# A change to a kernel

A Trainium2 kernel in Tile. Each change is traced through the code before it is run; then its result is given, and at the end why.

## The inputs

From the reference program:

~~~python
D_MODEL = 2048
BATCH = 1
SEQ = 256
DEPTH = 1
GDN_HEADS = D_MODEL // 256
GDN_HEAD_DIM = 128
GDN_WIDTH = GDN_HEADS * GDN_HEAD_DIM
CONV_WIDTH = 4
CHUNK = 64
DSA_HEADS = D_MODEL // 256
DSA_HEAD_DIM = 128
DSA_WIDTH = DSA_HEADS * DSA_HEAD_DIM
IDX_HEADS = D_MODEL // 256
IDX_HEAD_DIM = 64
TOPK_MAX = 256
Q_BLOCK = 128
REL_BUCKETS = 32
REL_MAX_DIST = 128
D_FF = -(-8 * D_MODEL // (3 * 256)) * 256
DEEPNORM_ALPHA = (2 * DEPTH) ** 0.25
DEEPNORM_BETA = (8 * DEPTH) ** -0.25
LN_EPS = 1e-5
RMS_EPS = 1e-6
SPLIT_SIZES = (
    3 * GDN_WIDTH,
    GDN_HEADS,
    GDN_HEADS,
    GDN_WIDTH,
    DSA_WIDTH, DSA_WIDTH, DSA_WIDTH,
    IDX_HEADS * IDX_HEAD_DIM,
    IDX_HEAD_DIM,
    IDX_HEADS,
    D_MODEL,
    D_MODEL,
)
D_IN = sum(SPLIT_SIZES)
kernel_name = 'hybrid_gdn_dsa_deepnorm_block'
_drawn_inputs = setup_inputs
def setup_inputs(seed: int = 0) -> dict:
    key = jax.random.key(seed)
    ks = jax.random.split(key, 16)
    f32 = jnp.float32
    def nrm(k, shape, scale):
        return jax.random.normal(k, shape, f32) * scale
    x = nrm(ks[0], (BATCH, SEQ, D_MODEL), 1.0)
    rel_bias = nrm(ks[1], (REL_BUCKETS, DSA_HEADS), 0.5)
    w_in = nrm(ks[2], (DEPTH, D_MODEL, D_IN), D_MODEL ** -0.5)
    conv_w = nrm(ks[3], (DEPTH, CONV_WIDTH, 3 * GDN_WIDTH), CONV_WIDTH ** -0.5)
    a_log = jnp.log(jax.random.uniform(ks[4], (DEPTH, GDN_HEADS), f32, 1.0, 16.0))
    dt = jnp.exp(jax.random.uniform(ks[5], (DEPTH, GDN_HEADS), f32, math.log(1e-3), math.log(1e-1)))
    dt_bias = dt + jnp.log(-jnp.expm1(-dt))
    gdn_norm_w = 1.0 + nrm(ks[6], (DEPTH, GDN_HEAD_DIM), 0.02)
    w_branch_a = nrm(ks[7], (DEPTH, GDN_WIDTH, D_MODEL), GDN_WIDTH ** -0.5)
    w_branch_b = nrm(ks[8], (DEPTH, DSA_WIDTH, D_MODEL), DSA_WIDTH ** -0.5)
    w_out = nrm(ks[9], (DEPTH, D_MODEL, D_MODEL), DEEPNORM_BETA * D_MODEL ** -0.5)
    ln1_g = 1.0 + nrm(ks[10], (DEPTH, D_MODEL), 0.02)
    ln1_b = nrm(ks[11], (DEPTH, D_MODEL), 0.02)
    w_ffn_in = nrm(ks[12], (DEPTH, D_MODEL, 2 * D_FF), D_MODEL ** -0.5)
    w_ffn_out = nrm(ks[13], (DEPTH, D_FF, D_MODEL), DEEPNORM_BETA * D_FF ** -0.5)
    ln2_g = 1.0 + nrm(ks[14], (DEPTH, D_MODEL), 0.02)
    ln2_b = nrm(ks[15], (DEPTH, D_MODEL), 0.02)
    return {'x': x, 'rel_bias': rel_bias, 'w_in': w_in, 'conv_w': conv_w, 'a_log': a_log,
            'dt_bias': dt_bias, 'gdn_norm_w': gdn_norm_w, 'w_branch_a': w_branch_a,
            'w_branch_b': w_branch_b, 'w_out': w_out, 'ln1_g': ln1_g, 'ln1_b': ln1_b,
            'w_ffn_in': w_ffn_in, 'w_ffn_out': w_ffn_out, 'ln2_g': ln2_g, 'ln2_b': ln2_b}
def setup_inputs(seed=0):
    import zlib
    import numpy as np
    out = dict(_drawn_inputs(seed))
    spreads = {}
    factors = {'gdn_norm_w': 23.3,
     'ln1_g': 2.751,
     'ln1_b': 2.789,
     'ln2_g': 21.509,
     'ln2_b': 21.274,
     'rel_bias': 6.121}
    for name, (base, spread) in spreads.items():
        noise = np.random.default_rng([zlib.crc32(name.encode()), seed]).standard_normal(out[name].shape)
        drawn = base * np.exp(spread * noise) if base else spread * noise
        out[name] = __import__('jax').numpy.asarray(drawn.astype(out[name].dtype))
    for name, factor in factors.items():
        out[name] = (out[name] * factor).astype(out[name].dtype)
    return out
~~~

## The kernel

This version passes the check below. Parts that the changes do not touch are left out, as marked.

~~~python
import math
from contextlib import ExitStack
import concourse.bass as bass
import concourse.tile as tile
from concourse import mybir
from concourse._compat import with_exitstack
F32 = mybir.dt.float32
F32R = mybir.dt.float32r
U32 = mybir.dt.uint32
AF = mybir.ActivationFunctionType
OP = mybir.AluOpType
AX = mybir.AxisListType
PSUM = bass.MemoryType.PSUM
DRAM = bass.MemoryType.DRAM
P = 128
S = 256
D = 2048
KT = D // P
H = 8
NTB = S // P
D_FF = 5632
FT = D_FF // P
ALPHA = 2.0 ** 0.25
LN_EPS = 1e-5
RMS_EPS = 1e-6
HD_SCALE = 128 ** -0.5
BIG = 1e30
TAKEN = -3e38
TOPK = 64
LEAD = 70
LN1_AHEAD = ((20, 20, 20), (38, 32, 22))
X1T_WAIT = (4, 5)
INV_WAIT = 6
VT_WAIT = 6
N_WARM = 9
C_ID, C_TRI, C_ONE, C_M1, C_M2, C_M3, C_LV, C_SH = 0, 128, 256, 384, 512, 640, 768, 960
C_N = 1088
@with_exitstack
def block_kernel(ctx: ExitStack, tc: tile.TileContext, xT, x, cpack, onehot, relb, convw, alog, dtb, gnw,
                 ws, wws, win, wba, wbb, wo, wfi, wfg, wfo, ln1g, ln1b, ln2g, ln2b, out):
    nc = tc.nc
    cst = ctx.enter_context(tc.tile_pool(name="cst", bufs=1, side="left"))
    wp = ctx.enter_context(tc.tile_pool(name="wp", bufs=4, side="left"))
    sm = ctx.enter_context(tc.tile_pool(name="sm", bufs=1, side="left"))
    acc = ctx.enter_context(tc.tile_pool(name="acc", bufs=4, space=PSUM))
    aux = ctx.enter_context(tc.tile_pool(name="aux", bufs=4, space=PSUM))
    dr = ctx.enter_context(tc.tile_pool(name="dr", bufs=1, space=DRAM))
    def ps_aux():
        return aux.tile([P, 512], F32, name="aux", tag="aux")
    def ps_acc():
        return acc.tile([P, 512], F32, name="acc", tag="acc")
    ident = cst.tile([P, P], F32, name="ident")
    ctx.enter_context(tc.manual_schedule(engines={mybir.EngineType.PE, mybir.EngineType.SP}))
    def chunk(src, pool=None, lead=LEAD):
        n = src.shape[1]
        pool = pool or wp
        with tc.high_priority(offset=lead):
            raw = wp.tile([P, n], F32, name="raw", tag="raw")
            nc.sync.dma_start(raw, src)
            hi = pool.tile([P, n], F32R, name="hi", tag="hi")
            nc.scalar.copy(hi, raw)
            lo = pool.tile([P, n], F32R, name="lo", tag="lo")
            nc.vector.tensor_sub(lo, raw, hi.bitcast(F32))
        return hi, lo
    chains = []
    done = {}
    clock = [0]
    def start(gen):
        chains.append([gen, clock[0]])
    def tick():
        clock[0] += 1
        for ch in list(chains):
            wait = ch[1]
            if isinstance(wait, str):
                if wait not in done or done[wait] >= clock[0]:
                    continue
            elif wait > clock[0]:
                continue
            try:
                n = next(ch[0])
            except StopIteration:
                chains.remove(ch)
                continue
            ch[1] = n if isinstance(n, str) else clock[0] + n
    def event(name):
        done[name] = clock[0]
    def finish():
        while chains:
            tick()
    def ws_mm(pss, hi, lo, k0, kn, rh, rl, ncol):
        per = hi.shape[1] // (ncol * P)
        hv = hi.rearrange("p (k c) -> p k c", k=per)
        lv = lo.rearrange("p (k c) -> p k c", k=per)
        for kk in range(per):
            k = k0 + kk
            for c in range(ncol):
                o = pss[c // 2][:, (c % 2) * S:(c % 2 + 1) * S]
                wh = hv[:, kk, c * P:(c + 1) * P]
                wl = lv[:, kk, c * P:(c + 1) * P]
                nc.tensor.matmul(o, wh, rh[:, k, :], start=(k == 0 and c % 2 == 0), stop=False,
                                 skip_group_check=True)
                nc.tensor.matmul(o, wh, rl[:, k, :], start=False, stop=False, skip_group_check=True)
                nc.tensor.matmul(o, wl, rh[:, k, :], start=False, stop=(k == kn - 1),
                                 skip_group_check=True)
    def group_ws(srcs):
        pss = [ps_acc(), ps_acc()]
        for ci, src in enumerate(srcs):
            hi, lo = chunk(src)
            hv = hi.rearrange("p (k c) -> p k c", k=4)
            lv = lo.rearrange("p (k c) -> p k c", k=4)
            for kk in range(4):
                k = 4 * ci + kk
                cs = [slice(c * P, (c + 1) * P) for c in range(2)]
                for c in range(2):
                    nc.tensor.matmul(pss[c], hv[:, kk, cs[c]], X2[k // 4][:, k % 4], start=(k == 0), stop=False,
                                     skip_group_check=True)
                for c in range(2):
                    nc.tensor.matmul(pss[c][:, :S], lv[:, kk, cs[c]], xh[:, k, :], start=False, stop=(k == KT - 1),
                                     skip_group_check=True)
            tick()
        return pss
    def join(dst, ps):
        t = p1.tile([P, S], F32, name="half2", tag="half2", bufs=2)
        nc.scalar.copy(t, ps[:, S:])
        nc.vector.tensor_add(dst, ps[:, :S], t)
    def xs_mm(ps, hi, lo, ci, n, lh, ll, tb):
        hv = hi.rearrange("p (k c) -> p k c", k=2)
        lv = lo.rearrange("p (k c) -> p k c", k=2)
        for kk in range(2):
            k = 2 * ci + kk
            xh = lh[:, k, tb * P:(tb + 1) * P]
            xl = ll[:, k, tb * P:(tb + 1) * P]
            nc.tensor.matmul(ps, xh, hv[:, kk], start=(k == 0), stop=False)
            nc.tensor.matmul(ps, xh, lv[:, kk], start=False, stop=False)
            nc.tensor.matmul(ps, xl, hv[:, kk], start=False, stop=(k == 2 * n - 1))
    def block_xs(srcs, lh, ll):
        pss = [ps_acc(), ps_acc()]
        for ci, src in enumerate(srcs):
            hi, lo = chunk(src)
            for tb in range(NTB):
                xs_mm(pss[tb], hi, lo, ci, len(srcs), lh, ll, tb)
            tick()
        return pss
    def block_xs_stag(srcs, lh, ll, extra, after):
        pss = [ps_acc(), ps_acc()]
        n = len(srcs)
        held = []
        for ci, src in enumerate(srcs):
            hi, lo = chunk(src, extra if n - 8 <= ci < n - 4 else None)
            xs_mm(pss[0], hi, lo, ci, n, lh, ll, 0)
            if ci < n - 8:
                xs_mm(pss[1], hi, lo, ci, n, lh, ll, 1)
            else:
                held.append((ci, hi, lo))
            tick()
        after(0, pss[0])
        for ci, hi, lo in held:
            xs_mm(pss[1], hi, lo, ci, n, lh, ll, 1)
            tick()
        after(1, pss[1])
    def split(hi, lo, src):
        nc.scalar.copy(hi, src)
        nc.vector.tensor_sub(lo, src, hi.bitcast(F32))
    def bc(ap, shape):
        return ap.to_broadcast(shape)
    padp = ctx.enter_context(tc.tile_pool(name="padp", bufs=1, side="right"))
    pad = padp.tile([P, 24], F32, name="pad")
    nc.vector.memset(pad, 0.0)
    pads = sm.tile([P, 16], F32, name="pads")
    nc.vector.memset(pads, 0.0)
    xs_ = ExitStack()
    xpool = xs_.enter_context(tc.tile_pool(name="xp", bufs=1, side="right"))
    X2 = [xpool.tile([P, KT // 4, 2, S], F32R, name=f"X2_{i}") for i in range(4)]
    XH = [t[:, :, 0] for t in X2]
    XL = [t[:, :, 1] for t in X2]
    class KV:
        def __init__(self, tiles):
            self.t = tiles
        def __getitem__(self, idx):
            p, k, r = idx
            return self.t[k // 4][p, k % 4, r]
    xh, xl = KV(XH), KV(XL)
    ph1 = ExitStack()
    p1 = ph1.enter_context(tc.tile_pool(name="p1", bufs=1, side="left"))
    def T(name, shape, dtype=F32):
        return p1.tile(shape, dtype, name=name)
# ... lines 187 to 208 left out
    def C(o, n=P, p=P):
        return cp[:p, o - P:o - P + n]
    def t16(name):
        return T(name, [P, NTB, H])
    bidx = [0]
    def w_in_block():
        b = bidx[0]
        bidx[0] += 1
        return [win[b, i] for i in range(8)]
    gidx = [0]
    def groups(chain, ev, *args):
        for c in (0, 2):
            b = gidx[0]
            gidx[0] += 1
            start(chain(c, group_ws([wws[b, k] for k in range(4)]), ev if c else None, *args))
    def join_chain(c, pss, ev, dst, free=None):
        if free:
            yield free
        for i, ps in enumerate(pss):
            join(dst[:, c + i], ps)
        if ev:
            event(ev)
    def need(*names):
        for n in names:
            assert n in done, n
    xraw = [s_vT, s_rv.rearrange("p a h d -> p (a h) d").rearrange("p (k two) d -> p k (two d)", two=2)]
    wsr = s_mn.rearrange("p a h d -> p (a h d)")
    wsh = oh_.rearrange("p h t -> p (h t)")
    wsl = ol_.rearrange("p h t -> p (h t)")
    warm = sm.tile([P, 1], F32, name="warm")
    nc.vector.memset(warm, 0.0)
    nc.scalar.copy(warm, warm)
    nc.vector.memset(s_bm[:, 0], 0.0)
    a = ps_aux()
    for _ in range(N_WARM):
        nc.tensor.matmul(a[:, :P], s_bm[:, 0, :P], s_bm[:, 0, P:], start=True, stop=True)
    pk = ps_aux()
    pss = [ps_acc(), ps_acc()]
    srcs = w_in_block()
    for i in range(8):
        k0 = 2 * i
        parts = [srcs[i]] if i > 2 else [srcs[i][:, :512], srcs[i][:, 512:]]
        for j, src in enumerate(parts):
            k, n = k0 + j, 2 // len(parts)
            xr = xraw[k // 8][:, k % 8:k % 8 + n, :]
            nc.sync.dma_start(xr, xT[:, k:k + n, :])
            split(XH[k // 4][:, k % 4:k % 4 + n], XL[k // 4][:, k % 4:k % 4 + n], xr)
            hi, lo = chunk(src, lead=0)
            ws_mm(pss, hi, lo, k0 + j, KT, xh, xl, 4)
        if i % 2:
            ww = slice((i - 1) * 256, (i + 1) * 256)
            nc.sync.dma_start(wsr[:, ww], ws[i // 2])
            split(wsh[:, ww], wsl[:, ww], wsr[:, ww])
            ws_mm([pk], wsh[:, ww], wsl[:, ww], k0 - 2, KT, xh, xl, 1)
        if i == 5:
            nc.sync.dma_start(ident, cpack[:, C_ID:C_ID + P])
            nc.sync.dma_start(cp, cpack[:, P:])
            for dst, src in ((cw, convw), (alog_t, alog), (dtb_t, dtb), (oneh[:32, :384], onehot),
                             (oneh[:32, 384:392], relb), (gnw_t, gnw)):
                nc.sync.dma_start(dst, src)
    smT = T("smT", [P, S])
    nc.scalar.copy(smT, pk[:, :S])
    kiT = T("kiT", [P, S])
    smt = T("smt", [P, NTB, 24])
    tab = T("tab", [H, 384])
    d_tab = dr.tile([16, H, 384], F32, name="d_tab")
# ... lines 275 to 277 left out
    half = t16("half")
    nc.gpsimd.memset(half, -0.5)
    def rsqrt(dst, src, n):
        nc.gpsimd.tensor_tensor(dst, src, n, op=OP.pow)
    def taps(y, src, c):
        nc.scalar.activation(y, src, AF.Copy, scale=cw[:, c, 3:4])
        for j in (1, 2, 3):
            nc.vector.scalar_tensor_tensor(y[:, j:], src[:, :S - j], cw[:, c, 3 - j:4 - j], y[:, j:],
                                           op0=OP.mult, op1=OP.add)
    def conv_first(dst, pss):
        for i in range(4):
            taps(dst[:, i, :], pss[i // 2][:, (i % 2) * S:(i % 2 + 1) * S], 8 + i)
        nc.scalar.activation(dst[:, 0:4], dst[:, 0:4], AF.Silu)
    def conv_chain(c, pss, ev, dst, c0):
        pres = []
        for ps in pss:
            pre = p1.tile([P, S], F32, name="pre", tag="pre", bufs=2)
            join(pre, ps)
            pres.append(pre)
        yield 1
        for i, pre in enumerate(pres):
            taps(dst[:, c + i, :], pre, c0 + c + i)
        yield 1
# ... lines 301 to 303 left out
    def v4(a):
        return a.rearrange("p (h j) -> p h j", h=4)
    def quad(fn):
        a = ps_aux()
        for i in range(4):
            fn(a[:, i * P:(i + 1) * P], i)
        return a
    def gates_chain():
        yield 1
        a = ps_aux()
        nc.tensor.matmul(a[:, :S], C(C_SH, P, 64), smT[0:64, :], start=True, stop=True)
        nc.vector.tensor_copy(kiT, a[:, :S])
        a = ps_aux()
        for tb in range(NTB):
            nc.tensor.transpose(a[:, tb * 24:(tb + 1) * 24], smT[64:88, tb * P:(tb + 1) * P], ident[64:88, 64:88])
        nc.vector.tensor_copy(smt.rearrange("p a b -> p (a b)"), a[:, :48])
        a = ps_aux()
        nc.tensor.matmul(a[:H, :384], oneh[:32, 384:392], oneh[:32, :384], start=True, stop=True)
        nc.scalar.copy(tab, a[:H, :384])
# ... lines 323 to 359 left out
        for tb in range(NTB):
# ... lines 361 to 372 left out
    def sumsq_q(h0):
        sq = s_ak.rearrange("p (h t) -> p h t", h=4)
        nc.scalar.activation(sq, s_qT[:, h0:h0 + 4], AF.Square)
        yield 3
        for tb in range(NTB):
            a = quad(lambda o, i: nc.tensor.transpose(o, sq[:, i, tb * P:(tb + 1) * P], ident))
            nc.vector.tensor_reduce(ssq[:, tb, h0:h0 + 4, None], v4(a), axis=AX.X, op=OP.add)
    rk2, rk, nb, nbe, rkb = t16("rk2"), t16("rk"), t16("nb"), t16("nbe"), t16("rkb")
    rq2, rq, fo = t16("rq2"), t16("rq"), t16("fo")
    d_m = dr.tile([4, NTB * H, 32, 32], F32, name="d_m")
    d_x = dr.tile([4, NTB * H, 32, 32], F32, name="d_x")
    def merge(b):
        n = P // (2 * b)
        hi = (64, P) if n == 1 else (0, P)
# ... lines 387 to 437 left out
        for tb in range(NTB):
            for hh in range(2):
                def gram(o, i):
                    kk = s_kT[:, hh * 4 + i, tb * P:(tb + 1) * P]
                    nc.tensor.matmul(o, kk, kk, start=True, stop=True)
# ... lines 443 to 504 left out
        for tb in range(NTB):
# ... lines 506 to 517 left out
    def heads4(fn):
        for hh in range(2):
            a = quad(lambda o, i: fn(o, hh * 4 + i))
            yield v4(a), slice(hh * 4, hh * 4 + 4)
    def mm1(o, l, r):
        nc.tensor.matmul(o, l, r, start=True, stop=True)
    def value_chain():
# ... lines 525 to 534 left out
        for a, hs in heads4(lambda o, h: nc.tensor.transpose(o, s_kT[:, h, 0:P], ident)):
            nc.vector.tensor_mul(kdec[:, hs], a, bc(kd[:, hs, None], [P, 4, P]))
        for a, hs in heads4(lambda o, h: mm1(o, s_u[:, h, :], s_rv[:, 0, h, :])):
            nc.scalar.copy(vn[:, 0, hs], a)
        yield 2
        for a, hs in heads4(lambda o, h: mm1(o, kdec[:, h, :], vn[:, 0, h, :])):
            nc.scalar.copy(st[:, hs], a)
        yield 1
        for a, hs in heads4(lambda o, h: mm1(o, s_in[:, 0, h, :], vn[:, 0, h, :])):
            nc.scalar.copy(so[:, 0, hs], a)
        yield 1
        for a, hs in heads4(lambda o, h: mm1(o, s_kT[:, h, P:], st[:, h, :])):
# ... lines 547 to 551 left out
        for a, hs in heads4(lambda o, h: mm1(o, s_qT[:, h, P:], st[:, h, :])):
            nc.vector.tensor_mul(so[:, 1, hs], a, bc(egc[:, 1, hs, None], [P, 4, P]))
        yield 1
        for a, hs in heads4(lambda o, h: mm1(o, s_u[:, H + h, :], s_rv[:, 1, h, :])):
# ... lines 556 to 558 left out
        for a, hs in heads4(lambda o, h: mm1(o, s_in[:, 1, h, :], vn[:, 1, h, :])):
            nc.vector.tensor_add(so[:, 1, hs], a, so[:, 1, hs])
        for tb in range(NTB):
            sqo = vn[:, tb]
            nc.scalar.activation(sqo, so[:, tb], AF.Square)
            nc.vector.tensor_reduce(fo[:, tb, :, None], sqo, axis=AX.X, op=OP.add)
        nc.vector.scalar_tensor_tensor(fo, fo, 1.0 / P, rq2, op0=OP.mult, op1=OP.mult)
        nc.vector.tensor_scalar(fo, fo, RMS_EPS, None, op0=OP.add)
        rsqrt(fo, fo, half)
        nc.gpsimd.tensor_mul(fo, fo, rq)
        event("o")
    qiT = s_bm[:, 0:4]
    am = {}
    def index_chain():
        yield "qi"
        yield 1
        for tb in range(NTB):
# ... lines 576 to 578 left out
            for g0 in range(0, H, 2 * nh):
                pair = [ps_aux(), ps_aux()]
                for i in range(2 * nh):
                    h = g0 + i
                    hp = slice((h % 2) * 64, (h % 2) * 64 + 64)
                    nc.tensor.matmul(pair[h % 2][:, (i // 2) * ns:(i // 2 + 1) * ns],
                                     qiT[hp, h // 2, tb * P:(tb + 1) * P], kiT[hp, :ns], start=True, stop=True)
                for odd in range(2):
                    rel = p1.tile([P, 512], F32, name="rel", tag="rel", bufs=2)
                    nc.scalar.activation(rel, pair[odd], AF.Relu)
                    for i in range(nh):
# ... lines 590 to 592 left out
                        if h == 0:
                            nc.vector.tensor_scalar(sc, r, wcol, None, op0=OP.mult)
                        else:
                            nc.vector.scalar_tensor_tensor(sc, r, wcol, sc, op0=OP.mult, op1=OP.add)
                yield 2
            nc.vector.tensor_add(sc[:, ns - P:], sc[:, ns - P:], C(C_M3))
# ... lines 599 to 601 left out
            for r in range(TOPK // 8):
                nc.vector.max(m8, cur)
                nc.vector.match_replace(wk, m8, cur, TAKEN)
                cur = wk
            nc.vector.tensor_scalar(wk, wk, 0.5 * TAKEN, -BIG, op0=OP.is_gt, op1=OP.mult)
            nc.vector.tensor_add(wk[:, ns - P:], wk[:, ns - P:], C(C_M3))
            am[tb] = wk
        for b in range(8):
            nc.gpsimd.dma_start(s_bm[b * 16:(b + 1) * 16],
                                bass.AP(tensor=d_tab.tensor, offset=d_tab.offset + 127 - 16 * b,
                                        ap=[[H * 384 - 1, 16], [384, H], [1, S]]))
        event("mask")
# ... lines 614 to 618 left out
    def attend_chain():
        yield "kb"
        yield "mask"
        yield "o"
        yield 1
        for tb in range(NTB):
            ns = P * (tb + 1)
            nh = 512 // ns
            L = lg[tb]
            nc.gpsimd.tensor_tensor(L, s_bm[:, :, S - ns:], bc(am[tb][:, None, :], [P, H, ns]), op=OP.add)
            for g0 in range(0, H, nh):
                a = ps_aux()
                for i in range(nh):
                    h = g0 + i
                    mm1(a[:, i * ns:(i + 1) * ns], qbT[:, h, tb * P:(tb + 1) * P], kbv[:, h, :ns])
                lv = L[:, g0:g0 + nh]
                nc.vector.scalar_tensor_tensor(lv, a.rearrange("p (h t) -> p h t", h=nh), HD_SCALE, lv,
                                               op0=OP.mult, op1=OP.add)
                if g0 + nh == 4:
                    yield 1
            mx = T(f"mx{tb}", [P, H])
            nc.vector.tensor_reduce(mx[:, :, None], L, axis=AX.X, op=OP.max, negate=True)
            sume = T(f"sume{tb}", [P, H])
            for h in range(H):
                nc.scalar.activation(L[:, h], L[:, h], AF.Exp, bias=mx[:, h:h + 1], accum_out=sume[:, h:h + 1])
            nc.vector.reciprocal(sume, sume)
            for h in range(H):
                nc.vector.tensor_scalar(L[:, h], L[:, h], sume[:, h:h + 1], None, op0=OP.mult)
            yield 1
        event("lg")
        yield 4
        for a, hs in heads4(lambda o, h: nc.tensor.transpose(o, lg[0][:, h, :], ident)):
            nc.scalar.copy(pt0[:, hs], a)
        yield 1
        for q in range(4):
            a = quad(lambda o, i: nc.tensor.transpose(o, lg[1][:, q * 2 + i // 2, (i % 2) * P:(i % 2 + 1) * P], ident))
            dst = pt1[:, q * 4:q * 4 + 4].rearrange("p h d -> p (h d)")
            if q % 2:
                nc.vector.tensor_copy(dst, a)
            else:
                nc.scalar.copy(dst, a)
            if q == 1:
                yield 1
        yield "vb"
        yield 2
        for tb in range(NTB):
            for hh in range(2):
                def pv(o, i):
                    h = hh * 4 + i
                    for kb in range(tb + 1):
                        nc.tensor.matmul(o, vb[:, kb, h * P:(h + 1) * P], pt0[:, h] if tb == 0 else pt1[:, h * 2 + kb],
                                         start=(kb == 0), stop=(kb == tb))
                a = quad(pv)
                hs = slice(hh * 4, hh * 4 + 4)
                split(oh_[:, hs, tb * P:(tb + 1) * P], ol_[:, hs, tb * P:(tb + 1) * P], v4(a))
            yield 1
        event("ob")
    zt = s_rv.rearrange("p a h d -> p a (h d)")
    def out_gate_chain():
        yield "z"
        nc.scalar.activation(s_rv, s_rv, AF.Silu)
        nc.gpsimd.tensor_tensor(s_rv.rearrange("p a h d -> p (a h) d"), s_rv.rearrange("p a h d -> p (a h) d"),
                                bc(gnw_t[:, None, :], [P, NTB * H, P]), op=OP.mult)
        for tb in range(NTB):
            for h in range(H):
                nc.vector.scalar_tensor_tensor(so[:, tb, h], so[:, tb, h], fo[:, tb, h:h + 1], s_rv[:, tb, h],
                                               op0=OP.mult, op1=OP.mult)
                if h % 4 == 3:
                    yield 2
        yield "bb"
        yield 2
        for tb in range(NTB):
            for a, hs in heads4(lambda o, h: nc.tensor.transpose(o, so[:, tb, h, :], ident)):
                split(oh_[:, hs, tb * P:(tb + 1) * P], ol_[:, hs, tb * P:(tb + 1) * P], a)
            yield 1
        event("oa")
    for ch in (gates_chain, key_chain, query_chain, value_chain, index_chain, attend_chain, out_gate_chain):
        start(ch())
    conv_first(s_kT, pss)
    event("kc0")
    for dst, h0, c0, ev in ((s_kT, 4, 12, "kc1"), (s_qT, 0, 0, "qc0"), (s_qT, 4, 4, "qc1"),
# ... lines 700 to 702 left out
    def token_block(dst, j, *free):
        pss = block_xs(w_in_block(), xh, xl)
        need(*free)
        for tb, ps in enumerate(pss):
            nc.scalar.copy(dst[:, tb, j * 512:(j + 1) * 512], ps)
    groups(join_chain, None, qbT[:, :4], "vt")
    groups(join_chain, None, qbT[:, 4:])
    groups(join_chain, None, kbv[:, :4], "inv")
    groups(join_chain, "kb", kbv[:, 4:], "inv")
    def gate(dst):
        for j in range(4):
            for tb, ps in enumerate(block_xs(w_in_block(), xh, xl)):
                nc.scalar.activation(dst[tb][:, j * 512:(j + 1) * 512], ps, AF.Sigmoid)
    def rows(t):
        return t.rearrange("p h t -> p (h t)")
    def transposed_split(src, j, tb):
        a = quad(lambda o, i: nc.tensor.transpose(o, src[tb][:, (j * 4 + i) * P:(j * 4 + i + 1) * P], ident))
        split(XH[j][:, :, tb * P:(tb + 1) * P], XL[j][:, :, tb * P:(tb + 1) * P], v4(a))
    def merged_chain(j):
        yield 1
        for tb in range(NTB):
            with tc.high_priority(offset=LEAD):
                transposed_split(ga, j, tb)
            yield 1
# ... lines 727 to 737 left out
    for j in range(4):
        js = slice(j * 512, (j + 1) * 512)
        for tb, ps in enumerate(block_xs([wbb[j, k] for k in range(4)], oh_, ol_)):
            nc.vector.tensor_mul(gb[tb][:, js], ps, gb[tb][:, js])
    event("bb")
# ... lines 743 to 745 left out
    for j in range(4):
        js = slice(j * 512, (j + 1) * 512)
        for tb, ps in enumerate(block_xs([wba[j, k] for k in range(4)], oh_, ol_)):
            gv = ga[tb][:, js]
            nc.vector.tensor_mul(gv, ps, gv)
            nc.vector.tensor_add(gv, gv, gb[tb][:, js])
        start(merged_chain(j))
    first = block_xs([wo[0, i] for i in range(8)], xh, xl)
    assert not chains
    ph1.close()
    rp = ctx.enter_context(tc.tile_pool(name="rp", bufs=1, side="left", reuse_waits="tile"))
    x1 = [rp.tile([P, D], F32, name=f"x1_{tb}") for tb in range(NTB)]
    for tb in range(NTB):
        nc.gpsimd.dma_start(x1[tb], x[:, tb, :])
    fh = ExitStack()
    hp_ = fh.enter_context(tc.tile_pool(name="hp", bufs=1, side="left", reuse_waits="tile"))
    hH, hL = [], []
    def h_tiles(pool, n):
        for _ in range(n):
            i = len(hH)
            hH.append(pool.tile([P, 4, S], F32R, name=f"hH{i}"))
            hL.append(pool.tile([P, 4, S], F32R, name=f"hL{i}"))
    h_tiles(hp_, 5)
    l1 = ExitStack()
    gp = l1.enter_context(tc.tile_pool(name="gp1", bufs=1, side="left", reuse_waits="tile"))
    ex = l1.enter_context(tc.tile_pool(name="ex1", bufs=4, side="left", reuse_waits="tile"))
    stats = {}
    hv = sm.tile([P, 1], F32, name="hv")
    nc.gpsimd.memset(hv, -0.5)
    def ln_load(pool, gsrc, bsrc):
        gt = pool.tile([P, D], F32, name="lng")
        bt = pool.tile([P, D], F32, name="lnb")
        nc.gpsimd.dma_start(gt, bass.AP(tensor=gsrc.tensor, offset=gsrc.offset, ap=[[0, P], [1, D]]))
        nc.gpsimd.dma_start(bt, bass.AP(tensor=bsrc.tensor, offset=bsrc.offset, ap=[[0, P], [1, D]]))
        return gt, bt
    def add_res(tb, j, ps):
        v = x1[tb][:, j * 512:(j + 1) * 512]
        nc.vector.scalar_tensor_tensor(v, v, ALPHA, ps, op0=OP.mult, op1=OP.add)
        if j == 0:
            stats[tb] = sm.tile([P, 4, 6], F32, name="stats", tag="stats", bufs=2)
        nc.vector.bn_stats(stats[tb][:, j, :], v)
    def ln(tb, gt, bt, after, ahead=(0, 0, 0)):
        def first(j):
            v = x1[tb][:, j * 512:(j + 1) * 512]
            nc.vector.scalar_tensor_tensor(v, v, mv[:, 0:1], gt[:, j * 512:(j + 1) * 512],
                                           op0=OP.subtract, op1=OP.mult)
        def second(j):
            v = x1[tb][:, j * 512:(j + 1) * 512]
            nc.vector.scalar_tensor_tensor(v, v, rs, bt[:, j * 512:(j + 1) * 512], op0=OP.mult, op1=OP.add)
            after(j, v)
        with tc.high_priority(offset=ahead[0]):
            mv = sm.tile([P, 2], F32, name="mv", tag="mv", bufs=2)
            nc.vector.bn_aggr(mv, stats[tb].rearrange("p a b -> p (a b)"))
            ve = sm.tile([P, 1], F32, name="ve", tag="ve", bufs=2)
            nc.vector.tensor_scalar(ve, mv[:, 1:2], LN_EPS, None, op0=OP.add)
            rs = sm.tile([P, 1], F32, name="rs", tag="rs", bufs=2)
            rsqrt(rs, ve, hv)
            first(0)
        with tc.high_priority(offset=ahead[1]):
            second(0)
        with tc.high_priority(offset=ahead[2]):
            for j in (1, 2, 3):
                first(j)
                second(j)
    g1, b1 = ln_load(gp, ln1g, ln1b)
    for j in range(3):
        for tb, ps in enumerate(first if j == 0 else block_xs([wo[j, i] for i in range(8)], xh, xl)):
            add_res(tb, j, ps)
    def x1T_chain(tb):
        yield X1T_WAIT[tb]
        for j in range(4):
            with tc.high_priority(offset=3 * LEAD):
                transposed_split(x1, j, tb)
            yield 1 + tb
    def wo_last(tb, ps):
        ahead = LN1_AHEAD[tb]
        with tc.high_priority(offset=ahead[0]):
            add_res(tb, 3, ps)
        ln(tb, g1, b1, lambda j, v: None, ahead)
        start(x1T_chain(tb))
    block_xs_stag([wo[3, i] for i in range(8)], xh, xl, ex, wo_last)
    fp = xs_.enter_context(tc.tile_pool(name="fp", bufs=2, side="right", reuse_waits="tile"))
    def gated(tb, ps):
        pv = ps.rearrange("p (f two c) -> p f two c", two=2, c=P)
        sg = fp.tile([P, 2, P], F32, name="sg", tag="sg")
        nc.scalar.activation(sg, pv[:, :, 0, :], AF.Silu)
        nc.vector.tensor_mul(sg, pv[:, :, 1, :], sg)
        return sg
    def h_chain(tb, sg):
        yield 2
        a = ps_aux()
        for i in range(2):
            nc.tensor.transpose(a[:, i * P:(i + 1) * P], sg[:, i, :], ident)
        ts = slice(tb * P, tb * P + P)
        split(hH[0][:, 0:2, ts], hL[0][:, 0:2, ts], a[:, :2 * P].rearrange("p (k t) -> p k t", k=2))
    block_xs_stag([wfi[k] for k in range(8)], xh, xl, ex, lambda tb, ps: start(h_chain(tb, gated(tb, ps))))
    l1.close()
    hp2 = fh.enter_context(tc.tile_pool(name="hp2", bufs=1, side="left", reuse_waits="tile"))
    h_tiles(hp2, 6)
    def f_chain(f, pss):
        yield 1
        t = fp.tile([P, 2, S], F32, name="ft", tag="ft")
        for i, ps in enumerate(pss):
            nc.scalar.copy(t[:, i], ps[:, S:])
            nc.vector.tensor_add(t[:, i], ps[:, :S], t[:, i])
        yield 1
        nc.scalar.activation(t[:, 0], t[:, 0], AF.Silu)
        nc.vector.tensor_mul(t[:, 1], t[:, 1], t[:, 0])
        yield 1
        split(hH[f // 4][:, f % 4], hL[f // 4][:, f % 4], t[:, 1])
    for f in range(2, FT):
        start(f_chain(f, group_ws([wfg[f - 2, k] for k in range(4)])))
    finish()
    xs_.close()
    hh_, hl_ = KV(hH), KV(hL)
    g2p = fh.enter_context(tc.tile_pool(name="gp2", bufs=1, side="right", reuse_waits="tile"))
    ex2 = fh.enter_context(tc.tile_pool(name="ex2", bufs=4, side="left", reuse_waits="tile"))
    g2, b2 = ln_load(g2p, ln2g, ln2b)
    for j in range(3):
        for tb, ps in enumerate(block_xs([wfo[j, i] for i in range(FT // 2)], hh_, hl_)):
            add_res(tb, j, ps)
    def fo_last(tb, ps):
        add_res(tb, 3, ps)
        ln(tb, g2, b2, lambda j, v: (nc.sync if j % 2 else nc.scalar).dma_start(
            out[tb * P:(tb + 1) * P, j * 512:(j + 1) * 512], v))
    block_xs_stag([wfo[3, i] for i in range(FT // 2)], hh_, hl_, ex2, fo_last)
    assert not chains
    fh.close()
def _consts():
    import numpy as np
    p = np.arange(P)
    c = np.zeros((P, C_N), np.float32)
    c[:, C_ID:C_ID + P] = np.eye(P)
    c[:, C_TRI:C_TRI + P] = p[:, None] <= p[None, :]
    c[:, C_ONE:C_ONE + P] = 1.0
    c[:, C_M1:C_M1 + P] = np.where(p[None, :] < p[:, None], 0.0, -BIG)
    c[:, C_M2:C_M2 + P] = np.where(p[None, :] >= p[:, None], 0.0, -BIG)
    c[:, C_M3:C_M3 + P] = np.where(p[None, :] <= p[:, None], 0.0, -BIG)
    for lv in range(3):
        b = 16 << lv
        n = 64 // b
        col = (np.arange(n)[:, None] * 2 * b + np.zeros((1, b), int)).reshape(-1)
        c[:, C_LV + 64 * lv:C_LV + 64 * (lv + 1)] = (p[:, None] // b * b) == col[None, :]
    c[:64, C_SH:C_SH + 64] = np.eye(64)
    c[:64, C_SH + 64:C_SH + 128] = np.eye(64)
    dist = np.maximum(255 - np.arange(384), 0)
    ratio = np.log(np.maximum(dist, 1).astype(np.float32) / np.float32(16)) / np.float32(math.log(8.0))
    large = np.minimum(16 + (ratio * np.float32(16)).astype(np.int32), 31)
    bucket = np.where(dist < 16, dist, large)
    oh = (np.arange(32)[:, None] == bucket[None, :]).astype(np.float32)
    return c, oh
def _arrays(i):
    import numpy as np
    def ca(a):
        return np.ascontiguousarray(a)
    x = np.asarray(i["x"])[0]
    w = np.asarray(i["w_in"])[0]
    def tiled(m, kt, ncol=512):
        k, n = m.shape
        return ca(m.reshape(k // (kt * P), kt, P, n // ncol, ncol).transpose(3, 0, 2, 1, 4)
                  .reshape(n // ncol, k // (kt * P), P, kt * ncol))
    o = dict(qkv=0, a=3072, b=3080, z=3088, qb=4112, kb=5136, vb=6160, qi=7184, ki=7696, wi=7760, ga=7768, gb=9816)
    small = np.concatenate([w[:, o["ki"]:o["ki"] + 64], w[:, o["wi"]:o["wi"] + 8], w[:, o["a"]:o["a"] + 8],
                            w[:, o["b"]:o["b"] + 8], np.zeros((D, 40), w.dtype)], axis=1)
    seq = [(1024, 1024), (0, 1024), (2048, 1024), (o["qi"], 512), (o["qb"], 1024), (o["kb"], 1024),
           (o["vb"], 1024), (o["z"], 1024), (o["gb"], 2048), (o["ga"], 2048)]
    wi = np.concatenate([w[:, s:s + n] for s, n in seq], axis=1)
    fm = slice(512, 1024 * 5 + 512)
    tm = np.concatenate([wi[:, :512], wi[:, fm.stop:]], axis=1)
    wf = np.asarray(i["w_ffn_in"])[0]
    wf = ca(wf.reshape(D, 2, FT, P).transpose(0, 2, 1, 3).reshape(D, 2 * D_FF))
    c, oh = _consts()
    cw = np.asarray(i["conv_w"])[0]
    return {
        "xT": ca(x.T.reshape(KT, P, S).transpose(1, 0, 2)),
        "x": ca(x.reshape(NTB, P, D).transpose(1, 0, 2)),
        "cpack": c,
        "onehot": oh,
        "relb": ca(np.asarray(i["rel_bias"])),
        "convw": ca(cw.T.reshape(24, P, 4).transpose(1, 0, 2)),
        "alog": ca(np.broadcast_to(np.asarray(i["a_log"]), (P, H))),
        "dtb": ca(np.broadcast_to(np.asarray(i["dt_bias"]), (P, H))),
        "gnw": ca(np.broadcast_to(np.asarray(i["gdn_norm_w"]), (P, P))),
        "ws": tiled(small, 4, P)[0],
        "wws": tiled(wi[:, fm], 4, 256),
        "win": tiled(tm, 2),
        "wba": tiled(np.asarray(i["w_branch_a"])[0], 2),
        "wbb": tiled(np.asarray(i["w_branch_b"])[0], 2),
        "wo": tiled(np.asarray(i["w_out"])[0], 2),
        "wfi": tiled(wf[:, :512], 2)[0],
        "wfg": tiled(wf[:, 512:], 4, 256),
        "wfo": tiled(np.asarray(i["w_ffn_out"])[0], 2),
        "ln1g": ca(np.asarray(i["ln1_g"])[0]),
        "ln1b": ca(np.asarray(i["ln1_b"])[0]),
        "ln2g": ca(np.asarray(i["ln2_g"])[0]),
        "ln2b": ca(np.asarray(i["ln2_b"])[0]),
    }
def kernel(**inputs):
    import numpy as _np
    import concourse.bacc as _bacc
    import concourse.tile as _tile
    from concourse.bass_utils import run_bass_kernel_spmd as _run
    nc = _bacc.Bacc("TRN2", target_bir_lowering=False, num_devices=1)
    arrays, args = {}, []
    for name, a in _arrays(inputs).items():
        arrays[f"in_{name}_dram"] = a
        args.append(nc.dram_tensor(f"in_{name}_dram", a.shape, mybir.dt.from_np(a.dtype), kind="ExternalInput").ap())
    args.append(nc.dram_tensor("out_0_dram", (S, D), F32, kind="ExternalOutput").ap())
    with _tile.TileContext(nc) as tc:
        block_kernel(tc, *args)
    r = _run(nc, [arrays], core_ids=[0])
    return r.results[0]["out_0_dram"].reshape(1, S, D)
~~~

## The check

Each version is built for the chip and then run in the instruction-level simulator with its race detector on. The run must end, and the outputs must be finite and agree with the reference within bounds. A version can fail by a data race, a semaphore race, a deadlock, NaN or inf, wrong values, a read of memory that it has not written, or a refusal by the build. The simulator fills memory that was never written with NaN and refuses most reads of bytes that still belong to an earlier tile. Tile gives a tile its slot at its first write; tiles of one tag take their slots in the order in which the code first writes them, while other ready work may be reordered; a deadlock over slots is found when the kernel is built. The race detector takes semaphore waits and drains, with what follows from them, as order. Queue order serves between TensorE's matmuls and transposes, except in the row-tile case below; on another engine it does not order a compute instruction's write after an earlier compute instruction's read, whatever the distance. It also counts as data races, when nothing orders them, two engines on one PSUM bank and 32-partition quadrant, reads included; two matmuls from different row tiles of one tiling mode into one bank and quadrant; and two Pool instructions in which different Q7 cores both read or both write the same 16 partitions, the cores being counted from each operand's start partition. A wait on an engine's compute instruction covers its earlier compute instructions. Most reads of SBUF or PSUM bytes last written under another tensor's name are refused, padding included.

## Change 1, to the kernel above

~~~diff
--- before.py
+++ after.py
@@ -32,6 +32,8 @@
 X1T_WAIT = (4, 5)
 INV_WAIT = 6
 VT_WAIT = 6
+WQ = tuple(range(2, 20, 2))
+HELD = 4
 N_WARM = 9
 C_ID, C_TRI, C_ONE, C_M1, C_M2, C_M3, C_LV, C_SH = 0, 128, 256, 384, 512, 640, 768, 960
 C_N = 1088
@@ -842,7 +844,7 @@
     l1.close()
     hp2 = fh.enter_context(tc.tile_pool(name="hp2", bufs=1, side="left", reuse_waits="tile"))
     h_tiles(hp2, 6)
-    def f_chain(f, pss):
+    def f_chain(f, pss, hq):
         yield 1
         t = fp.tile([P, 2, S], F32, name="ft", tag="ft")
         for i, ps in enumerate(pss):
@@ -850,25 +852,162 @@
             nc.vector.tensor_add(t[:, i], ps[:, :S], t[:, i])
         yield 1
         nc.scalar.activation(t[:, 0], t[:, 0], AF.Silu)
-        nc.vector.tensor_mul(t[:, 1], t[:, 1], t[:, 0])
-        yield 1
-        split(hH[f // 4][:, f % 4], hL[f // 4][:, f % 4], t[:, 1])
+        hs = t[:, 1] if hq is None else hq[:, f % 2]
+        nc.vector.tensor_mul(hs, t[:, 1], t[:, 0])
+        yield 1
+        split(hH[f // 4][:, f % 4], hL[f // 4][:, f % 4], hs)
+        if f // 2 in WQ and f % 2:
+            yield 1
+            a1, a2, b2 = hq[:, 0, :P], hq[:, 0, P:], hq[:, 1, P:]
+            g = fp.tile([P, 4, P], F32, name="fg", tag="fg", bufs=1)
+            nc.vector.tensor_sub(g[:, 0], a2, b2)
+            nc.vector.tensor_sub(g[:, 1], a1, g[:, 0])
+            nc.vector.tensor_sub(g[:, 2], a2, a1)
+            nc.vector.tensor_sub(g[:, 3], hq[:, 1, :P], g[:, 1])
+            gs = fp.tile([P, 2, 4, P], F32R, name="gs", tag="gs")
+            split(gs[:, 0], gs[:, 1], g)
+            nc.gpsimd.dma_start(d_g[WQ.index(f // 2)], gs.rearrange("p a b t -> p (a b t)").bitcast(F32))
+    d_g = dr.tile([len(WQ), P, 1024], F32, name="d_g")
+    hq = None
     for f in range(2, FT):
-        start(f_chain(f, group_ws([wfg[f - 2, k] for k in range(4)])))
+        if f // 2 in WQ and f % 2 == 0:
+            hq = fp.tile([P, 2, S], F32, name="hq", tag="hq")
+        start(f_chain(f, group_ws([wfg[f - 2, k] for k in range(4)]), hq if f // 2 in WQ else None))
     finish()
     xs_.close()
     hh_, hl_ = KV(hH), KV(hL)
+    mp_ = fh.enter_context(tc.tile_pool(name="mp", bufs=1, side="right", reuse_waits="tile"))
+    def pair_chunks(g, q, pool=None):
+        return [chunk(wfo[g, 2 * q + i], pool) for i in range(2)]
+    def part(cks, i, n):
+        hi, lo = cks[(i + n) % 2]
+        return hi[:, n * 512:(n + 1) * 512], lo[:, n * 512:(n + 1) * 512]
+    def mm3(o, xh, xl, hi, lo, first, last):
+        nc.tensor.matmul(o, xh, hi, start=first, stop=False)
+        nc.tensor.matmul(o, xh, lo, start=False, stop=False)
+        nc.tensor.matmul(o, xl, hi, start=False, stop=last)
+    def plain(bank, cks, q, i, n, tb):
+        k = 2 * q + i
+        ts = slice(tb * P, tb * P + P)
+        mm3(bank[2 * tb + n], hh_[:, k, ts], hl_[:, k, ts], *part(cks, i, n), k == 0, k == FT - 1)
+    def plain_pair(bank, g, q):
+        cks = pair_chunks(g, q)
+        for j in range(2):
+            for i, n in ((j, 0), (1 - j, 1)):
+                for tb in range(NTB):
+                    plain(bank, cks, q, i, n, tb)
+            tick()
+    def seven_pair(bank, wbank, g, q):
+        gt = wq.tile([P, 2, 4, P], F32R, name="gt", tag="gt", bufs=3)
+        with tc.high_priority(offset=LEAD):
+            ra = wp.tile([P, 1024], F32, name="raw", tag="raw")
+            nc.sync.dma_start(ra, wfo[g, 2 * q])
+            rb = wp.tile([P, 1024], F32, name="raw", tag="raw")
+            nc.sync.dma_start(rb, wfo[g, 2 * q + 1])
+            nc.sync.dma_start(gt.rearrange("p a b t -> p (a b t)").bitcast(F32), d_g[WQ.index(q)])
+            def parts(src, tag, pool, bufs):
+                n = src.shape[1]
+                hi = pool.tile([P, n], F32R, name=tag + "hi", tag=tag + "hi", bufs=bufs)
+                nc.scalar.copy(hi, src)
+                lo = pool.tile([P, n], F32R, name=tag + "lo", tag=tag + "lo", bufs=bufs)
+                nc.vector.tensor_sub(lo, src, hi.bitcast(F32))
+                return [(hi[:, i:i + 512], lo[:, i:i + 512]) for i in range(0, n, 512)]
+            b11, b22 = parts(ra, "", wp, None)
+            b21, = parts(rb[:, :512], "", wp, None)
+            b12 = rb[:, 512:]
+            t13 = wq.tile([P, 1024], F32, name="wt", tag="wt")
+            nc.vector.tensor_tensor(t13.rearrange("p (a n) -> p a n", a=2), ra.rearrange("p (a n) -> p a n", a=2),
+                                    bc(b12[:, None, :], [P, 2, 512]), op=OP.add)
+            t24 = wq.tile([P, 1024], F32, name="wt", tag="wt")
+            nc.vector.tensor_add(t24[:, :512], t13[:, :512], ra[:, 512:])
+            nc.vector.tensor_add(t24[:, 512:], t24[:, :512], rb[:, :512])
+            t1, t3 = parts(t13, "t", wq, 4)
+            t2, t4 = parts(t24, "t", wq, 4)
+        ka, kb = 2 * q, 2 * q + 1
+        t0, t1s = slice(0, P), slice(P, S)
+        first, last = q == WQ[0], q == wlast[g]
+        mm3(wbank[0], hh_[:, ka, t0], hl_[:, ka, t0], *b11, first, last)
+        mm3(bank[1], gt[:, 0, 3], gt[:, 1, 3], *b22, False, False)
+        mm3(bank[0], hh_[:, kb, t0], hl_[:, kb, t0], *b21, False, False)
+        tick()
+        mm3(wbank[1], gt[:, 0, 0], gt[:, 1, 0], *t1, first, last)
+        mm3(wbank[3], gt[:, 0, 2], gt[:, 1, 2], *t3, first, last)
+        mm3(wbank[2], gt[:, 0, 1], gt[:, 1, 1], *t2, first, last)
+        mm3(bank[2], hh_[:, kb, t1s], hl_[:, kb, t1s], *t4, False, False)
+        tick()
+    def out_block(tb, g, n):
+        j = 2 * g + n
+        return x1[tb][:, j * 512:(j + 1) * 512]
+    def seven_chain(g, wbank):
+        p1_, n5, n6, n7 = wbank
+        v11, v12, v21, v22 = (out_block(tb, g, n) for tb in range(NTB) for n in range(2))
+        def scaled(v, other, op=OP.add):
+            nc.vector.scalar_tensor_tensor(v, v, ALPHA, other, op0=OP.mult, op1=op)
+        yield 1
+        m = mp_.tile([P, 512], F32, name="wm", tag="wm")
+        nc.scalar.copy(m, n6)
+        scaled(v11, p1_)
+        nc.vector.tensor_sub(m, m, p1_)
+        yield 1
+        scaled(v12, m)
+        nc.vector.tensor_add(v12, v12, n5)
+        yield 1
+        nc.vector.tensor_add(m, m, n7)
+        scaled(v21, m, OP.subtract)
+        yield 1
+        scaled(v22, m)
+        nc.vector.tensor_add(v22, v22, n5)
+    def add_out(tb, g, n, ps):
+        v = out_block(tb, g, n)
+        nc.vector.tensor_add(v, v, ps)
+        if 2 * g + n == 0:
+            stats[tb] = sm.tile([P, 4, 6], F32, name="stats", tag="stats", bufs=2)
+        nc.vector.bn_stats(stats[tb][:, 2 * g + n, :], v)
+    wlast = (WQ[-1], WQ[-2])
+    wqs = ExitStack()
+    wq = wqs.enter_context(tc.tile_pool(name="wq", bufs=2, side="left", reuse_waits="tile"))
+    def group(g, ps_std, ps_w, n):
+        bank = [ps_std() for _ in range(4)]
+        wbank = [ps_w() for _ in range(4)]
+        for q in range(n):
+            if q in WQ and q <= wlast[g]:
+                seven_pair(bank, wbank, g, q)
+                if q == wlast[g]:
+                    start(seven_chain(g, wbank))
+            else:
+                plain_pair(bank, g, q)
+        return bank
+    bank = group(0, ps_acc, ps_aux, FT // 2)
+    assert not chains
+    for tb in range(NTB):
+        for n in range(2):
+            add_out(tb, 0, n, bank[2 * tb + n])
+    bank = group(1, ps_aux, ps_acc, FT // 2 - HELD)
+    wqs.close()
     g2p = fh.enter_context(tc.tile_pool(name="gp2", bufs=1, side="right", reuse_waits="tile"))
     ex2 = fh.enter_context(tc.tile_pool(name="ex2", bufs=4, side="left", reuse_waits="tile"))
     g2, b2 = ln_load(g2p, ln2g, ln2b)
-    for j in range(3):
-        for tb, ps in enumerate(block_xs([wfo[j, i] for i in range(FT // 2)], hh_, hl_)):
-            add_res(tb, j, ps)
-    def fo_last(tb, ps):
-        add_res(tb, 3, ps)
+    held = []
+    for q in range(FT // 2 - HELD, FT // 2):
+        cks = pair_chunks(1, q, ex2 if q < FT // 2 - HELD // 2 else None)
+        for j in range(2):
+            for i, n in ((j, 0), (1 - j, 1)):
+                plain(bank, cks, q, i, n, 0)
+            tick()
+        held.append((q, cks))
+    finish()
+    def ln2(tb):
         ln(tb, g2, b2, lambda j, v: (nc.sync if j % 2 else nc.scalar).dma_start(
             out[tb * P:(tb + 1) * P, j * 512:(j + 1) * 512], v))
-    block_xs_stag([wfo[3, i] for i in range(FT // 2)], hh_, hl_, ex2, fo_last)
+    for n in range(2):
+        add_out(0, 1, n, bank[n])
+    ln2(0)
+    for n in range(2):
+        for q, cks in held:
+            for i in range(2):
+                plain(bank, cks, q, i, n, 1)
+        add_out(1, 1, n, bank[2 + n])
+    ln2(1)
     assert not chains
     fh.close()
 def _consts():
@@ -904,6 +1043,11 @@
         k, n = m.shape
         return ca(m.reshape(k // (kt * P), kt, P, n // ncol, ncol).transpose(3, 0, 2, 1, 4)
                   .reshape(n // ncol, k // (kt * P), P, kt * ncol))
+    def paired(m):
+        v = m.reshape(FT // 2, 2, P, 2, 2, 512)
+        c = [np.stack([v[:, j, :, :, 0], v[:, 1 - j, :, :, 1]], axis=3) for j in range(2)]
+        v = np.stack(c, axis=1)
+        return ca(v.transpose(3, 0, 1, 2, 4, 5).reshape(2, FT, P, 1024))
     o = dict(qkv=0, a=3072, b=3080, z=3088, qb=4112, kb=5136, vb=6160, qi=7184, ki=7696, wi=7760, ga=7768, gb=9816)
     small = np.concatenate([w[:, o["ki"]:o["ki"] + 64], w[:, o["wi"]:o["wi"] + 8], w[:, o["a"]:o["a"] + 8],
                             w[:, o["b"]:o["b"] + 8], np.zeros((D, 40), w.dtype)], axis=1)
@@ -934,7 +1078,7 @@
         "wo": tiled(np.asarray(i["w_out"])[0], 2),
         "wfi": tiled(wf[:, :512], 2)[0],
         "wfg": tiled(wf[:, 512:], 4, 256),
-        "wfo": tiled(np.asarray(i["w_ffn_out"])[0], 2),
+        "wfo": paired(np.asarray(i["w_ffn_out"])[0]),
         "ln1g": ca(np.asarray(i["ln1_g"])[0]),
         "ln1b": ca(np.asarray(i["ln1_b"])[0]),
         "ln2g": ca(np.asarray(i["ln2_g"])[0]),
~~~

### Trace

1. The hunks, in order.
 - Constants `WQ = (2,4,...,18)` (nine entries) and `HELD = 4`.
 - `f_chain` takes `hq`. For `f // 2 in WQ` the product goes to `hq[:, f % 2]`; after the odd f it builds `g`, splits it into `gs` and stores `gs` to DRAM `d_g`. New tags in `fp`: `hq` (2), `fg` (1), `gs` (2).
 - The output FFN is rewritten: `pair_chunks`, `plain`, `seven_pair` (seven products in Winograd form), `seven_chain`, `add_out`, two `group` calls, a held tail. Eight PSUM banks are in use: four `acc`, four `aux`. New pools are `mp` (right) and `wq` (left).
 - `paired` repacks `wfo` to `[2, FT, P, 1024]`.

2. `paired`: `m` is [5632, 2048], reshaped to (q22, i2, P, g2, n2, 512). `v[:, j, :, :, 0]` is (22, P, 2, 512); stacking with `v[:, 1-j, :, :, 1]` on axis 3 gives (22, P, g, 2, 512). Stacking on axis 1 gives (22, j, P, g, 2, 512), and the transpose (3,0,1,2,4,5) gives (g, q, j, P, n, 512). So chunk 2q+j holds n=0 of k=2q+j and n=1 of k=2q+1-j. `part(cks, i, n)` takes `cks[(i+n)%2]`: i=0, n=1 gives chunk 1, whose second half is k=2q. Correct. In `seven_pair`, `ra` = [B11 | B22] and `rb` = [B21 | B12]. The names match.

3. The algebra. A11 = h(ka, t0), A12 = h(kb, t0), A21 = h(ka, t1), A22 = h(kb, t1). In `f_chain`, `hq[:, 0]` is f even (ka), `hq[:, 1]` is kb. So a1=A11, a2=A21, b2=A22.
 - g0 = A21-A22, which is -(A22-A21). g1 = A11-A21+A22 = S2. g2 = A21-A11. g3 = A12-S2.
 - t13 = ra + b12 on each half: T1 = B11+B12, T3 = B22+B12.
 - t24 first = T1 + B22 = T2 = B11+B12+B22; second = T2 + B21 = T4.
 Is this Winograd with signs altered? Standard, with S1 = A21+A22, needs B12-B11, so here B12 and A21 have flipped signs. Substitute A21=-a, B12=-b: S1 = A22-A21, S2 = S1+... : standard S2 = S1-A11, giving A22-A21-A11. The printed g1 has +A11, so direct expansion is needed.

4. The expansion, with a=A11, b=A12, c=A21, d=A22 and B entries e=B11, f=B12, g=B21, h=B22.
 - P1 = a·e. `wbank[1]` N5 = (c-d)(e+f). `wbank[2]` N6 = (a-c+d)(e+f+h). `wbank[3]` N7 = (c-a)(f+h).
 - bank0 += b·g. bank1 += (b-a+c-d)·h. bank2 += d(e+f+h+g).
 - `seven_chain`: m = N6 - P1. v11 += P1; v11 total ae+bg. Right.
 - v12 += m + N5, with bank1. N6 = ae+af+ah-ce-cf-ch+de+df+dh. m = af+ah-ce-cf-ch+de+df+dh. Adding N5 = ce+cf-de-df gives af+ah-ch+dh. Adding bank1 = bh-ah+ch-dh gives af+bh. Right.
 - m += N7 = cf+ch-af-ah gives -ce+de+df+dh. `scaled(v21, m, OP.subtract)` gives ALPHA·v21 + ce-de-df-dh; bank2 = de+df+dh+dg. Sum ce+dg. Right.
 - v22 = m + N5 = -ce+de+df+dh+ce+cf-de-df = cf+dh; no bank3 term. Right.
 ALPHA is applied to each v once; `add_out` adds without scaling. The residual is right.

5. Which q go where. Group 0: `wlast[0]`=18, nine sevens. Group 1: `wlast[1]`=16, so q=18 is plain; `n` = 22-4 = 18, so q runs 0..17. Held q=18..21 include q=18 as plain. `d_g` entry 8 is used in group 0 only. `first` is q==2, `last` q==18 or 16. For bank[3], plain q=0 starts with k==0 and the last is k=43. bank[0..2] start at q=0 too, and the sevens use start False. Odd q and q=0, 20 are plain. Each bank's start covers its whole [128,512] output. In the held part, tb 0 reaches k=43 on banks 0 and 1, tb 1 on banks 2 and 3.

6. PSUM slots. Group 0 takes 4 acc and 4 aux. Before it, `finish()` ran, and all earlier tiles have their last accesses traced, so they release. Group 1: `bank` = aux slots, first written at q=0. The aux slots hold group 0's wbank, whose readers are `seven_chain`, started at q=18 of group 0 with `yield 1`s; five stages over ticks of q=19,20,21. Is it finished by then? `start` uses wait=clock; each tick takes one stage if due. Chain clock c: the tick at c+1 runs to the first `yield 1` (returns 1, due at c+2), and so on. Ticks needed: stage "yield 1", stage 1, 2, 3, 4 with end: 5 `next` calls. Ticks available: 3 plain pairs × 2 = 6. `assert not chains` passes: the fifth call raises StopIteration and removes the chain. Group 1's wbank uses acc, first written at q=2, after `add_out` reads bank. PE is on manual order: q=0, 1 write aux, then q=2 acc. The readers depend on group 0 matmuls only, so no cycle.

7. Group 1 chain: started at q=16; q=17 gives 2 ticks, the held loop gives 8. It ends; `finish()` then loops nothing. The `add_out(0,1,...)` is traced after, so order on x1 is right. `ln_load` allocates no x1. `stats`: group 0 makes it for both tb at 2g+n==0, bufs=2 of tag `stats`; earlier LN1 stats are dead. `add_out` on tb 0 n 0 creates, n 1 reuses, and each slot j of 4 is written: 0,1 in group 0, 2,3 in group 1. All 24 values are written before `bn_aggr`.

8. `hq` lifetime and rotation. `hq` is created for f=4, 8, 12, ... (f//2 = 2, 4, ...). bufs=2 and the first write is by f_chain. Its last reader is the chain of f odd after 3 further stages. f=4's tile first written in the third `next`; each group_ws has 4 ticks, so chain f ends before chain f+2 starts. Chain ordering is kept. `fg` with one buffer: g written, read by the split, next use 4 f later. `gs` is held till its DMA store completes.

9. The `fg` reads: `a1` spans hq[:, 0, :128]; written by even f for the full 256 columns. `split(gs[:,0], gs[:,1], g)`: 3-D [P,4,P] both sides; `hi.bitcast(F32)` of a slice is the form used elsewhere. The `gs.rearrange("p a b t -> p (a b t)")` gives 1024 columns, matching `d_g[...]`.

10. DRAM order. `d_g` is a Tile pool tile; the gpsimd store and the later sync load are tracked as write and read. `d_g` is defined after `f_chain`'s definition but before the loop calls it. The SP load at q=2 waits on a store long issued. The last q=18 comes from f=37; fine. `gt` F32R is loaded through a bitcast of F32, with bytes already rounded by the split, so a float32r matmul sees rounded values. Could the builder reject F32R data produced by a DMA typed F32? The Trainium skill does not say. `hH` tiles come from engine writes; the gt DMA is the one new route. Both sides are F32, so no cast occurs and SP may issue it.

11. Chunks and slots in `seven_pair`. `raw` has 4 slots, `hi`/`lo` from wp 4 each: default tag "hi" at [P,1024]. `parts(ra,"",wp,None)` gives "hi"/"lo" [P,1024]; `parts(rb[:, :512])` [P,512] in the same tag, sized to the maximum. `bufs=None` presumably takes the pool's. Loop `for i in range(0,n,512)` is right. Ordering of first writes per tag: hi, lo as coded. `wt` bufs 2: t13, t24 both live; `t24` reads t13, then parts read both; next pair waits. `thi` with 4: two per pair. `parts` reads `t24` after both halves are written. The matmul queue order per pair frees them in turn, and nothing waits on a later PE item.

12. Does the manual SP order cause a cycle? SP issue: ra, rb, gt, in code order. gt has 3 slots, freed by matmuls three pairs earlier; the loads behind it serve later matmuls only. No cycle.

13. Space on the left at `wq`. cst ident 512; wp raw, hi, lo at 4 × 4096 × 3 = 49152; rp 16384; hp 5 × 2 × 4096 = 40960; hp2 6 × 8192 = 49152. Sum 156160, plus sm (small). Left sum 209408. Right: pad 96 or padded, wm 2048. Total about 211.5 KB, with about 208 KiB (about 212,800 bytes). In bytes: 209408 + 2048 + 96 = 211552, leaving about 1,250 for sm. sm: pads 64, warm 4, hv 4, stats 2×96 = 192, mv 16, ve 8, rs 8, about 296 bytes printed. If each is padded to 32 bytes: pads 64, warm 32, hv 32, stats 192, mv, ve, rs 64 each, total 512; pad 96. That gives 212064, below about 212,800 by about 750. Other `sm` or `cst` tiles may lie in lines 187 to 208, which are left out. It fits on the printed lines, tightly.

14. Was `fp` closed? It was entered in `xs_`, closed by `xs_.close()` before `mp`. During the f loop: left 156160+; right X2 4 × 4096 = 16384 bytes each... one tile is 4·2·256·4 = 8192, four give 32768. fp: sg 2×1024, ft 2×2048, hq 2×2048, fg 2048, gs 2×4096: 20480. Total 209408 + 96 + 512 = 210016. It fits. The tail: wq closed, gp2 16384 right and ex2 hi/lo 4×8192 = 32768 left: 49152, below wq.

15. Held chunks. ex2 takes q=18,19 (4 hi, 4 lo), wp takes q=20,21 (4 and 4). All eight stay live until tb 1; slots suffice. ex2 lies over wq's bytes; `reuse_waits` orders it. The ex2 writes wait for matmuls of q≤16, ahead on PE.

16. Engine legality. `scaled(v, m)` reads at most one PSUM operand; `m - p1_` likewise; `add(v12, n5)` likewise. No Vector instruction takes two PSUM inputs. The Pool instruction is only a DMA. Same-bank access by ACT `copy(m, n6)` and later readers is ordered by Tile. `ln2(0)` reads x1 of tb 0 while PE fills banks 2 and 3, different banks.

17. Accuracy: Winograd terms in hi/lo pairs keep about the same error with modest growth; nine of 22 pairs are used and sums are of similar size. Nothing is large.

18. No fault was found. The riskiest new access is the `gt` read back from `d_g` as F32R, closed by the Tile-tracked DRAM tile and the `gs` split; second is the tight left and right space, which the sum in step 13 places inside 208 KiB by under 1 KiB, with unprinted tiles as the remaining doubt. The forecast is that the check is met.

Verdict before the run: it passes the check (chance of passing: 71 in 100).

### Result

The version read memory that it had not written, or went out of bounds.

~~~text
RuntimeError: Attempt to read data for psum tensor acc_10997 (id: 281) accessed memory that's potentially conflicting with
  - acc_10880 (line 53, id: 278)
~~~

## Trying a fix

The message names `acc_10997` as the PSUM tensor read and `acc_10880` (line 53) as the one whose bytes conflict. In group 0 `ps_acc` supplies `bank`. `plain_pair` at q=0, j=0 visits (i, n) = (0, 0), then (1, 1). The second gives k=1 on `bank[1]` and `bank[3]`, so `k == 0` is false and their first matmul accumulates onto bytes of an earlier tile; `acc_10997` is likely `bank[1]`. At j=1, k=0 would start the bank and discard k=1. Step 5 of the trace missed this order. Change 1 added it. At q=21 the held loop likewise stops `bank[1]` at k=43 before k=42. The flags must follow issue position: j in `plain_pair` and the held loop, i in the last loop. Reordering the products instead would need both chunks at once.

~~~diff
--- before.py
+++ after.py
@@ -887,8 +887,9 @@
         nc.tensor.matmul(o, xh, lo, start=False, stop=False)
         nc.tensor.matmul(o, xl, hi, start=False, stop=last)
-    def plain(bank, cks, q, i, n, tb):
+    def plain(bank, cks, q, i, n, tb, pos):
         k = 2 * q + i
         ts = slice(tb * P, tb * P + P)
-        mm3(bank[2 * tb + n], hh_[:, k, ts], hl_[:, k, ts], *part(cks, i, n), k == 0, k == FT - 1)
+        mm3(bank[2 * tb + n], hh_[:, k, ts], hl_[:, k, ts], *part(cks, i, n),
+            q == 0 and pos == 0, q == FT // 2 - 1 and pos == 1)
     def plain_pair(bank, g, q):
         cks = pair_chunks(g, q)
@@ -896,5 +897,5 @@
             for i, n in ((j, 0), (1 - j, 1)):
                 for tb in range(NTB):
-                    plain(bank, cks, q, i, n, tb)
+                    plain(bank, cks, q, i, n, tb, j)
             tick()
     def seven_pair(bank, wbank, g, q):
@@ -993,5 +994,5 @@
         for j in range(2):
             for i, n in ((j, 0), (1 - j, 1)):
-                plain(bank, cks, q, i, n, 0)
+                plain(bank, cks, q, i, n, 0, j)
             tick()
         held.append((q, cks))
@@ -1006,5 +1007,5 @@
         for q, cks in held:
             for i in range(2):
-                plain(bank, cks, q, i, n, 1)
+                plain(bank, cks, q, i, n, 1, i)
         add_out(1, 1, n, bank[2 + n])
     ln2(1)
~~~

Each of the four banks now starts at its first product of q=0 and stops at its last product of q=21, so no matmul accumulates onto another tile's bytes and k=1 is kept in `bank[1]` and `bank[3]`. The patch adds no tile, instruction or wait. What remains is a second fault the first one hid, such as the float32r readback through `d_g` or the error growth of the seven products; the recounted algebra makes wrong signs unlikely. Chance of passing: 86 in 100.

The patched version passed the check.

The pass bears out the cause: with start and stop tied to issue position, the refused read is gone and the values agree. It was not run on a chip. The patch cures the fault in both groups and both token blocks. No part of the change and no overlap is given up. The stop flags were mended in the same run, so nothing shows that they alone would have failed. No other printed place needs mending.

## Why change 1 failed

The rule, from the Trainium skill's PSUM page, is that the first matmul issued in a bank and quadrant must clear the written bits (unless the region is set to 0 first and no matmul clears them); a later one that clears them overwrites. Before the change, `k = 2 * ci + kk` in `xs_mm` rose in issue order.

A chip would be harmed (not run): by that page the late start drops the k=1 product with no error, so the n=1 columns would miss one of 44 contraction tiles.

The trace in hindsight. Step 5 went wrong: "For bank[3], plain q=0 starts with k==0" and "bank[0..2] start at q=0 too". It checked that k=0 occurs at q=0, and assumed that it is issued first. That holds for `bank[0]` and `bank[2]`, but not for `bank[1]` and `bank[3]`. Step 2 had already worked out that chunk 2q+j holds the other k for n=1, which is why the order flips, but this was not carried to the flags.

The same step's "the last is k=43" fails likewise for n=1 in group 0, where k=42 follows it; so it does on `bank[1]` in the held loop of group 1. The patched version passed with the flags alone changed, so the algebra of step 4 and the readback of step 10 hid no second fault that the check finds.

To carry over. When a change permutes the order of contraction tiles for some output banks, write out the issued k sequence per bank and check that the start flag falls on the first matmul issued there, not merely on k=0.
